# A change to a kernel

A Trainium2 kernel in Tile for eight cores. Each change is traced through the code before it is run; then its result is given, and at the end why.

## The inputs

From the reference program:

~~~python
D_MODEL = 1024
BATCH = 1
SEQ = 2048
DEPTH = 1
CHUNK = 64
Q_BLOCK = 128
D_MIX = D_MODEL
GDN_HEADS = 4
GDN_HEAD_DIM = 128
GDN_WIDTH = GDN_HEADS * GDN_HEAD_DIM
FOX_HEADS = 8
FOX_HEAD_DIM = (D_MIX - GDN_WIDTH) // FOX_HEADS
FOX_WIDTH = FOX_HEADS * FOX_HEAD_DIM
CONV_K = 4
DEEP_ALPHA = (2.0 * DEPTH) ** 0.25
DEEP_BETA = (8.0 * DEPTH) ** -0.25
LN_EPS = 1e-5
NORM_EPS = 1e-6
IN_SIZES = (3 * GDN_WIDTH, GDN_WIDTH, GDN_HEADS, GDN_HEADS,
            FOX_WIDTH, FOX_WIDTH, FOX_WIDTH, FOX_WIDTH, FOX_HEADS)
IN_COLS = sum(IN_SIZES)
kernel_name = "hymba_gdn_fox_deepnorm_layer"
_drawn_inputs = setup_float32
def setup_float32(seed: int = 0) -> dict:
    key = jax.random.key(0)
    ks = jax.random.split(key, 11)
    x = jax.random.normal(ks[0], (BATCH, SEQ, D_MODEL), jnp.float32)
    col_scale = np.concatenate([
        np.ones(2 * GDN_WIDTH), np.full(GDN_WIDTH, DEEP_BETA),
        np.ones(GDN_WIDTH + 2 * GDN_HEADS),
        np.ones(2 * FOX_WIDTH), np.full(FOX_WIDTH, DEEP_BETA),
        np.ones(FOX_WIDTH + FOX_HEADS)]).astype(np.float32)
    w_in = (jax.random.normal(ks[1], (DEPTH, D_MODEL, IN_COLS), jnp.float32)
            * (D_MODEL ** -0.5) * jnp.asarray(col_scale))
    conv_w = jax.random.normal(ks[2], (DEPTH, CONV_K, 3 * GDN_WIDTH), jnp.float32) * (CONV_K ** -0.5)
    a_log = jnp.log(jax.random.uniform(ks[3], (DEPTH, GDN_HEADS), jnp.float32, 1.0, 16.0))
    dt = jnp.exp(jax.random.uniform(ks[4], (DEPTH, GDN_HEADS), jnp.float32,
                                    float(np.log(1e-3)), float(np.log(1e-1))))
    dt_bias = dt + jnp.log(-jnp.expm1(-dt))
    gdn_norm_w = 1.0 + 0.1 * jax.random.normal(ks[5], (DEPTH, GDN_HEAD_DIM), jnp.float32)
    fox_f_bias = jax.random.uniform(ks[6], (DEPTH, FOX_HEADS), jnp.float32, 1.0, 4.0)
    w_out = (jax.random.normal(ks[7], (DEPTH, D_MIX, D_MODEL), jnp.float32)
             * (D_MIX ** -0.5) * DEEP_BETA)
    ln_g = 1.0 + 0.1 * jax.random.normal(ks[8], (DEPTH, D_MODEL), jnp.float32)
    ln_b = 0.1 * jax.random.normal(ks[9], (DEPTH, D_MODEL), jnp.float32)
    return {"x": x, "w_in": w_in, "conv_w": conv_w, "a_log": a_log, "dt_bias": dt_bias,
            "gdn_norm_w": gdn_norm_w, "fox_f_bias": fox_f_bias, "w_out": w_out,
            "ln_g": ln_g, "ln_b": ln_b}
def setup_float32(seed=0):
    import zlib
    import numpy as np
    out = dict(_drawn_inputs(seed))
    spreads = {}
    factors = {'fox_f_bias': 127.24}
    for name, (base, spread) in spreads.items():
        noise = np.random.default_rng([zlib.crc32(name.encode()), seed]).standard_normal(out[name].shape)
        drawn = base * np.exp(spread * noise) if base else spread * noise
        out[name] = __import__('jax').numpy.asarray(drawn.astype(out[name].dtype))
    for name, factor in factors.items():
        out[name] = (out[name] * factor).astype(out[name].dtype)
    return out
def setup_inputs():
    return {k: jnp.asarray(v).astype(jnp.bfloat16) for k, v in setup_float32(0).items()}
~~~

## The kernel

This version passes the check below. Parts that the changes do not touch are left out, as marked.

~~~python
import numpy as np
import ml_dtypes
from concourse import mybir
import concourse.bass as bass
A = mybir.AluOpType
F = mybir.ActivationFunctionType
X = mybir.AxisListType.X
bf = mybir.dt.bfloat16
f32 = mybir.dt.float32
i32 = mybir.dt.int32
GROUPS = [list(range(8))]
ALPHA = 2.0 ** 0.25
NEG = -1e30
def input_shard_spec():
    return {}
def _consts():
    i = np.arange(128)
    ident = np.eye(128)
    mT = np.where(i[:, None] > i[None, :], NEG, 0.0)
    mN = mT.T
    lev = []
    for b in (1, 2, 4, 8, 16, 32, 64):
# ... lines 23 to 28 left out
    tri = (i[:, None] <= i[None, :]) * 1.0
    cf = np.concatenate([tri, np.ones((128, 128))], axis=1)
    return cb.astype(ml_dtypes.bfloat16), cf.astype(np.float32)
def kernel(tc, ins, outs):
    nc = tc.nc
    V, S, G, T = nc.vector, nc.scalar, nc.gpsimd, nc.tensor
    x, w_in, w_out, out = ins["x"][0], ins["w_in"][0], ins["w_out"][0], outs[0][0]
    pid = nc.partition_id()
# ... lines 37 to 41 left out
    fl_d = nc.inline_tensor(np.tile(np.array([[0, 0, 0, 0, 1, 1, 1, 1]], np.float32), (128, 1)), name="fl_const")
    NCB = cb_np.shape[1]
    with tc.sbuf_pool(name="main", bufs=1) as P, tc.sbuf_pool(name="work", bufs=2) as W, tc.sbuf_pool(name="p1", bufs=3) as P1P, tc.psum_pool(name="psum", bufs=1) as PP:
        NB = {"g": 3, "fs": 2, "ft": 2, "fo": 1}
        def ps(dt=f32, tag="g"):
            return PP.tile([128, 512 if dt == f32 else 1024], dt, name="ps_" + tag, tag=tag, bufs=NB[tag])
        cyc = [0]
        def pse(dt=f32):
            cyc[0] += 1
            return ps(dt, ("g", "fs", "g", "ft", "g", "fs", "ft")[cyc[0] % 7])
        zt = P.tile([128, 512], bf, name="zt")
# ... lines 53 to 56 left out
        ep_cm = tc.sbuf_pool(name="early", bufs=1)
        EP = ep_cm.__enter__()
        def wcols(col, n):
            return w_in.rearrange("(k p) c -> p k c", p=128)[:, :, bass.ds(col, n)]
        wqk = EP.tile([128, 8, 128], bf, name="wqk")
        wvz = EP.tile([128, 8, 129], bf, name="wvz")
        wg = EP.tile([128, 8, 16], bf, name="wg")
        wz = EP.tile([128, 8, 130], bf, name="wz")
        wqkv = EP.tile([128, 8, 384], bf, name="wqkv")
        xT = EP.tile([128, 8, 2048], bf, name="xT")
        xo = EP.tile([128, 8, 1040], bf, name="xo")
        cb = P.tile([128, NCB], bf, name="cb")
        cf = P.tile([128, 256], f32, name="cf")
        flg = P.tile([128, 8], f32, name="flg")
        sc_b = P.tile([128, 3], bf, name="sc_b")
        crow = P.tile([4, 3, 128], bf, name="crow")
        nw = P.tile([128, 128], bf, name="nw")
        wo = P.tile([128, 8, 1024], bf, name="wo")
        xr = P.tile([128, 2, 1024], bf, name="xr")
        lng = P.tile([128, 1024], bf, name="lng")
        lnb = P.tile([128, 1024], bf, name="lnb")
        wgd = w_in.rearrange("(k p) c -> p k c", p=128)
        Q = nc.sync
        Q.dma_start(out=wqkv[:, :, 128:256], in_=wcols(512 + head * 128, 128))
        Q.dma_start_transpose(out=xo[:, :, 0:16], in_=x[bass.ds(half * 1008, 16), :])
        Q.dma_start_transpose(out=xo[:, :, 16:528], in_=x[bass.ds(half * 1024, 512), :])
        Q.dma_start(out=wg[:, :, 0:8], in_=wgd[:, :, 2048:2056])
        Q.dma_start(out=wg[:, :, 8:16], in_=wgd[:, :, 4104:4112])
        Q.dma_start(out=flg[:], in_=fl_d[:, :])
        Q.dma_start(out=wz[:, :, 0:128], in_=wcols(1536 + head * 128, 128))
        Q.dma_start(out=wqkv[:, :, 0:128], in_=wcols(head * 128, 128))
        Q.dma_start_transpose(out=xo[:, :, 528:1040], in_=x[bass.ds(half * 1024 + 512, 512), :])
        Q.dma_start(out=crow[:], in_=ins["conv_w"][0].rearrange("j (t c) -> j t c", t=3)[:, :, bass.ds(head * 128, 128)])
        Q.dma_start(out=cb[:, 0:384], in_=cb_d[:, 0:384])
        Q.dma_start(out=wqkv[:, :, 256:384], in_=wcols(1024 + head * 128, 128))
        Q.dma_start(out=sc_b[:, 0:1], in_=ins["a_log"][0:1, bass.ds(head, 1)].partition_broadcast(128))
        Q.dma_start(out=sc_b[:, 1:2], in_=ins["dt_bias"][0:1, bass.ds(head, 1)].partition_broadcast(128))
        Q.dma_start(out=sc_b[:, 2:3], in_=ins["fox_f_bias"][0:1, bass.ds(pid, 1)].partition_broadcast(128))
        Q.dma_start(out=cf[:], in_=cf_d[:, :])
        Q.dma_start(out=nw[:], in_=ins["gdn_norm_w"][0:1, :].partition_broadcast(128))
        Q.dma_start(out=wqk[:, :, 0:64], in_=wcols(2056 + pid * 64, 64))
        Q.dma_start(out=wqk[:, :, 64:128], in_=wcols(2568 + pid * 64, 64))
        Q.dma_start_transpose(out=xT[:, :, 0:512], in_=x[0:512, :])
        Q.dma_start(out=cb[:, 384:NCB], in_=cb_d[:, 384:NCB])
        Q.dma_start(out=wvz[:, :, 0:64], in_=wcols(3080 + pid * 64, 64))
        Q.dma_start(out=wvz[:, :, 64:128], in_=wcols(3592 + pid * 64, 64))
        for i in range(1, 4):
            Q.dma_start_transpose(out=xT[:, :, 512 * i:512 + 512 * i], in_=x[512 * i:512 * i + 512, :])
        Q.dma_start(out=wo[:], in_=w_out.rearrange("(k p) d -> p k d", p=128))
        for p in range(2):
            Q.dma_start(out=xr[:, p, :], in_=x[bass.ds(pid * 128 + 1024 * p, 128), :])
        Q.dma_start(out=lng[:], in_=ins["ln_g"][0:1, :].partition_broadcast(128))
        Q.dma_start(out=lnb[:], in_=ins["ln_b"][0:1, :].partition_broadcast(128))
        ident = cb[:, 0:128]
        maskT, maskN = cb[:, 128:256], cb[:, 256:384]
        m1, m1T = cb[:, 384:512], cb[:, 512:640]
        levm = [cb[:, 640 + 64 * l:704 + 64 * l] for l in range(6)]
        onesb = cb[:, 1024:1152]
        tri, onesf = cf[:, 0:128], cf[:, 128:256]
        sc = P.tile([128, 3], f32, name="sc")
        nega = P.tile([128, 1], f32, name="nega")
        nwh = P.tile([128, 128], bf, name="nwh")
        def rsqrt(dst, src, n):
            xs = W.tile([128, n], f32, name="rs_x", tag=f"rs_x{n}")
            y = W.tile([128, n], f32, name="rs_y", tag=f"rs_y{n}")
            t = W.tile([128, n], f32, name="rs_t", tag=f"rs_t{n}")
            V.tensor_copy(out=xs[:], in_=src)
            V.tensor_scalar(out=t[:].bitcast(i32), in0=xs[:].bitcast(i32), scalar1=1, scalar2=None, op0=A.logical_shift_right)
            V.tensor_scalar(out=y[:].bitcast(i32), in0=t[:].bitcast(i32), scalar1=-1.0, scalar2=1597463007.0, op0=A.mult, op1=A.add)
            for it in range(3):
                V.tensor_tensor(out=t[:], in0=y[:], in1=y[:], op=A.mult)
                V.scalar_tensor_tensor(out=t[:], in0=t[:], scalar=-0.5, in1=xs[:], op0=A.mult, op1=A.mult)
                V.scalar_tensor_tensor(out=(dst if it == 2 else y[:]), in0=t[:], scalar=1.5, in1=y[:], op0=A.add, op1=A.mult)
        qa = P.tile([128, 2048], bf, name="qa")
        ka = P.tile([128, 2048], bf, name="ka")
        G.memset(qa[64:128, :], 0.0)
        G.memset(ka[64:128, :], 0.0)
        G.memset(qa[64:67, :], 1.0)
        G.memset(ka[96:98, :], 1.0)
        vv = P.tile([128, 16, 65], bf, name="vv")
        G.memset(vv[:, :, 64:65], 2.0)
        zs = P.tile([128, 16, 64], bf, name="zs")
        yg24 = P.tile([128, 24], f32, name="yg24")
        def fox_proj(i):
            p_ = ps(tag="fs")
            for k in range(8):
                T.matmul(p_[:], lhsT=wqk[:, k, :], rhs=xT[:, k, 512 * i:512 + 512 * i], start=k == 0, stop=k == 7)
            S.activation(out=qa[0:64, 512 * i:512 * i + 512], in_=p_[0:64, :], func=F.Copy, scale=0.125)
            V.tensor_copy(out=ka[0:64, 512 * i:512 * i + 512], in_=p_[64:128, :])
        def fox_nat(t0, n):
            p_ = ps(tag="ft")
            for j in range(n):
                c0 = 128 * (t0 + j)
                for k in range(8):
                    T.matmul(p_[:, 129 * j:129 * j + 129], lhsT=xT[:, k, c0:c0 + 128], rhs=wvz[:, k, :], start=k == 0, stop=k == 7)
            pv = p_[:, 0:129 * n].rearrange("p (n c) -> p n c", c=129)
            V.tensor_copy(out=vv[:, t0:t0 + n, 0:64], in_=pv[:, :, 0:64])
            th = W.tile([128, 3, 64], bf, name="fth")
            S.activation(out=th[:, 0:n, :], in_=pv[:, :, 64:128], func=F.Tanh, scale=0.5)
            V.scalar_tensor_tensor(out=zs[:, t0:t0 + n, :], in0=th[:, 0:n, :], scalar=1.0, in1=pv[:, :, 64:128], op0=A.add, op1=A.mult)
            V.tensor_scalar(out=yg24[:, t0:t0 + n], in0=pv[:, :, 128], scalar1=sc[:, 2:3], scalar2=-1.0, op0=A.add, op1=A.mult)
        pre = EP.tile([128, 3, 1032], bf, name="pre")
        zn = P.tile([128, 8, 128], bf, name="zn")
        blog = P.tile([128, 8], f32, name="blog")
        def gproj(t, u, eng):
            p_ = pse()
            for k in range(8):
                T.matmul(p_[:], lhsT=wqkv[:, k, 128 * t:128 * t + 128], rhs=xo[:, k, 16 + 512 * u:528 + 512 * u], start=k == 0, stop=k == 7)
            if eng is S:
                S.activation(out=pre[:, t, 8 + 512 * u:520 + 512 * u], in_=p_[:], func=F.Copy)
            else:
                V.tensor_copy(out=pre[:, t, 8 + 512 * u:520 + 512 * u], in_=p_[:])
        def ghalo():
            p_ = pse()
            for t in range(3):
                for k in range(8):
                    T.matmul(p_[:, 8 * t:8 * t + 8], lhsT=wqkv[:, k, 128 * t:128 * t + 128], rhs=xo[:, k, 8:16], start=k == 0, stop=k == 7)
            V.tensor_copy(out=pre[:, :, 0:8], in_=p_[:, 0:24].rearrange("p (t c) -> p t c", c=8))
        def gnat(t0, n):
            p_ = pse()
            for j in range(n):
                for k in range(8):
                    T.matmul(p_[:, 130 * j:130 * j + 130], lhsT=xo[:, k, 16 + 128 * (t0 + j):144 + 128 * (t0 + j)], rhs=wz[:, k, :], start=k == 0, stop=k == 7)
            pv = p_[:, 0:130 * n].rearrange("p (n c) -> p n c", c=130)
            V.tensor_copy(out=blog[:, t0:t0 + n], in_=pv[:, :, 128])
            V.tensor_scalar(out=yg24[:, 16 + t0:16 + t0 + n], in0=pv[:, :, 129], scalar1=sc[:, 1:2], scalar2=None, op0=A.add)
            th = W.tile([128, 3, 128], bf, name="gth")
            S.activation(out=th[:, 0:n, :], in_=pv[:, :, 0:128], func=F.Tanh, scale=0.5)
            V.scalar_tensor_tensor(out=zn[:, t0:t0 + n, :], in0=th[:, 0:n, :], scalar=1.0, in1=pv[:, :, 0:128], op0=A.add, op1=A.mult)
        gproj(1, 0, V)
        V.tensor_copy(out=wz[:, :, 128:129], in_=wg[:, :, bass.ds(head, 1)])
        V.tensor_copy(out=wz[:, :, 129:130], in_=wg[:, :, bass.ds(head + 4, 1)])
        V.tensor_copy(out=wvz[:, :, 128:129], in_=wg[:, :, bass.ds(pid + 8, 1)])
        V.tensor_scalar(out=xo[:, :, 0:16], in0=xo[:, :, 0:16], scalar1=flg[:, bass.ds(pid, 1)], scalar2=None, op0=A.mult)
        V.tensor_copy(out=sc[:], in_=sc_b[:])
        S.activation(out=nega[:], in_=sc[:, 0:1], func=F.Exp)
        V.tensor_scalar(out=nega[:], in0=nega[:], scalar1=-1.0, scalar2=None, op0=A.mult)
# ... lines 194 to 199 left out
        beta = P.tile([128, 8], f32, name="beta")
        sp = P.tile([128, 24], f32, name="sp")
        tg_ = P.tile([128, 24], f32, name="tg_")
        spl = P.tile([128, 24, 3], bf, name="spl")
        r1 = P.tile([128, 24], f32, name="r1")
        def softplus(sl):
            V.scalar_tensor_tensor(out=tg_[:, sl], in0=yg24[:, sl], scalar=-1.0, in1=yg24[:, sl], op0=A.mult, op1=A.min)
            S.activation(out=tg_[:, sl], in_=tg_[:, sl], func=F.Exp)
            S.activation(out=tg_[:, sl], in_=tg_[:, sl], func=F.Ln, bias=1.0)
            V.scalar_tensor_tensor(out=sp[:, sl], in0=yg24[:, sl], scalar=0.0, in1=tg_[:, sl], op0=A.max, op1=A.add)
        def split3(sl, src):
            V.tensor_copy(out=spl[:, sl, 0], in_=src)
            V.tensor_tensor(out=r1[:, sl], in0=src, in1=spl[:, sl, 0], op=A.subtract)
            V.tensor_copy(out=spl[:, sl, 1], in_=r1[:, sl])
            V.tensor_tensor(out=r1[:, sl], in0=r1[:, sl], in1=spl[:, sl, 1], op=A.subtract)
            V.tensor_copy(out=spl[:, sl, 2], in_=r1[:, sl])
        S.activation(out=beta[:], in_=blog[:], func=F.Tanh, scale=0.5)
        V.tensor_scalar(out=beta[:], in0=beta[:], scalar1=0.5, scalar2=0.5, op0=A.mult, op1=A.add)
        softplus(slice(16, 24))
        V.tensor_scalar(out=sp[:, 16:24], in0=sp[:, 16:24], scalar1=nega[:, 0:1], scalar2=None, op0=A.mult)
        p_ = pse()
        T.matmul(p_[:, 0:8], lhsT=tri, rhs=sp[:, 16:24], start=True, stop=True)
        T.matmul(p_[:, 8:16], lhsT=onesf, rhs=sp[:, 16:24], start=True, stop=True)
        gcl = P.tile([128, 16], f32, name="gcl")
        V.tensor_copy(out=gcl[:], in_=p_[:, 0:16])
        gc, gl = gcl[:, 0:8], gcl[:, 8:16]
        split3(slice(16, 24), gc)
        bcrow = P.tile([3, 1024], bf, name="bcrow")
        p_ = pse(bf)
        for j in range(8):
            T.transpose(p_[0:3, 128 * j:128 * j + 128], spl[:, 16 + j, :], ident)
        S.activation(out=bcrow[:], in_=p_[0:3, :], func=F.Copy)
        eg = P.tile([128, 3, 8], f32, name="eg")
        V.tensor_copy(out=eg[:, 0:2, :], in_=gcl[:].rearrange("p (a c) -> p a c", a=2))
        V.tensor_tensor(out=eg[:, 2, :], in0=gl, in1=gc, op=A.subtract)
        S.activation(out=eg[:], in_=eg[:], func=F.Exp)
        ngc = P.tile([128, 8], f32, name="ngc")
        V.tensor_scalar(out=ngc[:], in0=gc, scalar1=-1.0, scalar2=None, op0=A.mult)
        cw = P.tile([128, 3, 4], f32, name="cw")
        p_ = pse(bf)
        for t in range(3):
            T.transpose(p_[:, 4 * t:4 * t + 4], crow[:, t, :], ident[0:4, 0:4])
        V.tensor_scalar(out=cw[:], in0=p_[:, 0:12].rearrange("p (t j) -> p t j", j=4), scalar1=0.5, scalar2=None, op0=A.mult)
        dg = EP.tile([128, 12, 128], bf, name="dg")
# ... lines 244 to 250 left out
        qkv = P.tile([128, 3, 1024], bf, name="qkv")
        sq = P.tile([128, 2, 1024], bf, name="sq")
        def conv(t, u):
# ... lines 254 to 257 left out
            th = W.tile([128, 512], bf, name="cth")
# ... lines 259 to 272 left out
        def norms(t):
            p_ = pse()
            for j in range(8):
                T.matmul(p_[:, j:j + 1], lhsT=sq[:, t, 128 * j:128 * j + 128], rhs=onesb[:, 0:1], start=True, stop=True)
            ss = P.tile([128, 8], f32, name=f"ss{t}")
            V.tensor_scalar(out=ss[:], in0=p_[:, 0:8], scalar1=1e-6, scalar2=None, op0=A.add)
            rn = P.tile([128, 8], f32, name=f"rn{t}")
            rsqrt(rn[:], ss[:], 8)
            return ss, rn
        ss, rk = norms(1)
        irk = P.tile([128, 8], f32, name="irk")
        V.tensor_tensor(out=irk[:], in0=ss[:], in1=rk[:], op=A.mult)
        av = P.tile([128, 8], f32, name="av")
        V.tensor_tensor(out=av[:], in0=rk[:], in1=rk[:], op=A.mult)
        V.tensor_tensor(out=av[:], in0=av[:], in1=beta[:], op=A.mult)
        khs = P.tile([128, 8], f32, name="khs")
        V.tensor_tensor(out=khs[:], in0=av[:], in1=eg[:, 2, :], op=A.mult)
        for i in range(4):
            fox_proj(i)
            fox_nat(4 * i, 3)
            fox_nat(4 * i + 3, 1)
        softplus(slice(0, 16))
        p_ = ps(tag="ft")
        T.matmul(p_[:, 0:16], lhsT=tri, rhs=sp[:, 0:16], start=True, stop=True)
        T.matmul(p_[:, 16:32], lhsT=onesf, rhs=sp[:, 0:16], start=True, stop=True)
        cum = P.tile([128, 32], f32, name="cum")
        V.tensor_copy(out=cum[:], in_=p_[:, 0:32])
        pre16 = P.tile([128, 16], f32, name="pre16")
        V.tensor_tensor_scan(out=pre16[:], data0=onesf[:, 0:16], data1=cum[:, 16:32], initial=0.0, op0=A.mult, op1=A.add)
        V.tensor_tensor(out=cum[:, 1:16], in0=cum[:, 1:16], in1=pre16[:, 0:15], op=A.add)
        split3(slice(0, 16), cum[:, 0:16])
        for g in range(4):
            p_ = ps(bf, tag="fs")
            for j in range(4):
                T.transpose(p_[0:3, 128 * j:128 * j + 128], spl[:, 4 * g + j, :], ident)
            S.activation(out=ka[64:67, 512 * g:512 * g + 512], in_=p_[0:3, 0:512], func=F.Copy)
        V.tensor_scalar(out=nwh[:], in0=nw[:], scalar1=0.5, scalar2=None, op0=A.mult)
        G.tensor_tensor(out=zn[:], in0=zn[:], in1=nwh[:].unsqueeze(1).to_broadcast([128, 8, 128]), op=A.mult)
        _, rnq = norms(0)
        rq = P.tile([128, 8], f32, name="rq")
        V.tensor_scalar(out=rq[:], in0=rnq[:], scalar1=128.0 ** -0.5, scalar2=None, op0=A.mult)
        qg = P.tile([128, 1024], bf, name="qg")
        E = P.tile([128, 8, 128], bf, name="E")
        Wv = P.tile([128, 8, 128], bf, name="Wv")
        Wk = P.tile([128, 8, 128], bf, name="Wk")
        Kh = P.tile([128, 8, 128], bf, name="Kh")
        ZI = P.tile([128, 8, 2, 128], bf, name="ZI")
        ZT = P.tile([128, 8, 128], bf, name="ZT")
        UT = P.tile([128, 2, 2, 4, 128], bf, name="UT")
        wTn = P.tile([128, 8, 128], bf, name="wTn")
        P1 = []
        for bt in range(2):
            c4 = slice(4 * bt, 4 * bt + 4)
            pe_ = ps()
            T.matmul(pe_[:], lhsT=onesb[0:3, :], rhs=bcrow[:, 512 * bt:512 * bt + 512], start=True, stop=True)
            ebc = W.tile([128, 512], bf, name="ebc")
# ... lines 329 to 347 left out
            for jj in range(2):
# ... lines 349 to 352 left out
                for j in range(2):
                    c = 4 * bt + 2 * jj + j
                    V.scalar_tensor_tensor(out=ZI[:, c, :, :], in0=pg[:, 256 * j:256 * j + 256].rearrange("p (a c) -> p a c", a=2), scalar=av[:, c:c + 1], in1=E[:, c, :].unsqueeze(1).to_broadcast([128, 2, 128]), op0=A.mult, op1=A.mult)
            pz = ps(bf)
            for j in range(4):
                T.transpose(pz[:, 128 * j:128 * j + 128], ZI[:, 4 * bt + j, 1, :], ident)
            S.activation(out=ZT[:, c4, :], in_=pz[:, 0:512].rearrange("p (n c) -> p n c", c=128), func=F.Copy)
            V.tensor_tensor(out=UT[:, bt, 0], in0=ZI[:, c4, 1, :], in1=m1.unsqueeze(1).to_broadcast([128, 4, 128]), op=A.mult)
            V.tensor_tensor(out=UT[:, bt, 0], in0=UT[:, bt, 0], in1=ident.unsqueeze(1).to_broadcast([128, 4, 128]), op=A.add)
            pz = ps(bf)
            for j in range(4):
                T.transpose(pz[:, 128 * j:128 * j + 128], UT[:, bt, 0, j, :], ident)
            S.activation(out=UT[:, bt, 1], in_=pz[:, 0:512].rearrange("p (n c) -> p n c", c=128), func=F.Copy)
        for l in range(6):
            b = 2 ** (l + 1)
            P1.append(P1P.tile([128, 8, 128], bf, name="P1", tag="P1"))
            G.memset(P1[l][:], 0.0)
            def cols(ap, hi):
                return ap.rearrange("p (n h b) -> p n h b", h=2, b=b)[:, :, hi, :]
            def cols4(bt):
                v = UT[:, bt]
                na = 2 if l < 5 else 1
                return bass.AP(v.tensor, v.offset + b, [list(v.ap[0]), [512 - b, na], [2 * b, 256 // b], [1, b]])
            for bt in range(2):
                p1 = ps()
                for j in range(4):
                    T.matmul(p1[:, 64 * j:64 * j + 64].rearrange("p (n b) -> p n b", b=b), lhsT=ZT[:, 4 * bt + j, :], rhs=cols(UT[:, bt, 0, j], 1), start=True, stop=True)
# ... lines 380 to 385 left out
                for j in range(4):
                    T.matmul(pu[:, 64 * j:64 * j + 64].rearrange("p (n b) -> p n b", b=b), lhsT=UT[:, bt, 1, j], rhs=cols(P1[l][:, 4 * bt + j], 1), start=False, stop=l == 5 and j == 3)
                if l < 5:
                    for j in range(4):
                        T.matmul(pu[:, 256 + 64 * j:320 + 64 * j].rearrange("p (n b) -> p n b", b=b), lhsT=P1[l][:, 4 * bt + j], rhs=cols(UT[:, bt, 1, j], 0), start=False, stop=j == 3)
                S.activation(out=cols4(bt), in_=pv, func=F.Copy)
        for bt in range(2):
            pw = ps()
            for j in range(4):
                c = 4 * bt + j
                T.matmul(pw[:, 128 * j:128 * j + 128], lhsT=Wk[:, c, :], rhs=UT[:, bt, 0, j], start=True, stop=True)
            S.activation(out=wTn[:, 4 * bt:4 * bt + 4, :], in_=pw[:].rearrange("p (n c) -> p n c", c=128), func=F.Copy, scale=-1.0)
        Sf = [P.tile([128, 256], f32, name=f"Sf{i}") for i in range(2)]
        Sb = [P.tile([128, 256], bf, name=f"Sb{i}") for i in range(2)]
        G.memset(Sf[0][:, 0:128], 0.0)
        V.tensor_copy(out=Sf[0][:, 128:256], in_=ident)
        V.tensor_copy(out=Sb[0][:], in_=Sf[0][:])
        ol = P.tile([128, 8, 128], f32, name="ol")
        oPT = P.tile([128, 8, 128], bf, name="oPT")
        for c in range(8):
            s0, s1 = c % 2, (c + 1) % 2
            pa = ps()
            T.matmul(pa[:, 0:256], lhsT=wTn[:, c, :], rhs=Sb[s0][:], start=True, stop=False)
            T.matmul(pa[:, 0:128], lhsT=UT[:, c // 4, 0, c % 4], rhs=Wv[:, c, :], start=False, stop=True)
            vt = W.tile([128, 256], bf, name="vt")
            S.activation(out=vt[:], in_=pa[:, 0:256], func=F.Copy)
# ... lines 412 to 423 left out
        sall = P.tile([128, 12, 128], bf, name="sall")
        G.memset(sall[:, 0:4, :], 0.0)
        with tc.collective(replica_groups=GROUPS, shared_outs=[sall[:, 4:12, :]], sems=1) as cc:
            (recv,) = cc.sems
            cc.remote_dma_broadcast_einops(sall[:, 4:12, :], Sb[0][:, 0:128], remote_sem=recv, repeat="R p f -> S p R f")
            cc.wait_inc(recv, 16, acquire=[sall[:, 4:12, :]])
        sA = P.tile([128, 128], bf, name="sA")
        V.tensor_copy(out=sA[:], in_=sall[:, bass.ds(pid, 1), :].rearrange("p a f -> p (a f)"))
        sso = P.tile([128, 8], f32, name="sso")
        for bt in range(2):
            po = ps()
            for j in range(4):
                T.matmul(po[:, 128 * j:128 * j + 128], lhsT=oPT[:, 4 * bt + j, :], rhs=sA[:], start=True, stop=True)
            V.tensor_tensor(out=ol[:, 4 * bt:4 * bt + 4, :], in0=ol[:, 4 * bt:4 * bt + 4, :], in1=po[:].rearrange("p (n c) -> p n c", c=128), op=A.add)
            for j in range(4):
                c = 4 * bt + j
                jk = W.tile([128, 128], bf, name="jk")
                S.activation(out=jk[:], in_=ol[:, c, :], func=F.Square, accum_out=sso[:, c:c + 1])
        rr = P.tile([128, 8], f32, name="rr")
        V.tensor_tensor(out=sso[:], in0=sso[:], in1=rq[:], op=A.mult)
        V.tensor_tensor(out=sso[:], in0=sso[:], in1=rq[:], op=A.mult)
        V.tensor_scalar(out=sso[:], in0=sso[:], scalar1=1.0 / 128, scalar2=1e-6, op0=A.mult, op1=A.add)
        rsqrt(rr[:], sso[:], 8)
        V.tensor_tensor(out=rr[:], in0=rr[:], in1=rq[:], op=A.mult)
        ygT = P.tile([128, 8, 128], bf, name="ygT")
        for bt in range(2):
            p_ = ps(bf)
            yg = W.tile([128, 4, 128], bf, name="yg")
            for j in range(4):
                c = 4 * bt + j
                V.scalar_tensor_tensor(out=yg[:, j, :], in0=ol[:, c, :], scalar=rr[:, c:c + 1], in1=zn[:, c, :], op0=A.mult, op1=A.mult)
                T.transpose(p_[:, 128 * j:128 * j + 128], yg[:, j, :], ident)
            V.tensor_copy(out=ygT[:, 4 * bt:4 * bt + 4, :], in_=p_[:, 0:512].rearrange("p (n c) -> p n c", c=128))
        rg = P.tile([128, 8, 128], bf, name="rg")
        with tc.collective(replica_groups=GROUPS, shared_outs=[rg[:]], sems=1) as cc:
            (recv,) = cc.sems
            cc.remote_dma_broadcast_einops(rg[:], ygT[:], remote_sem=recv, rearrange="R p S f -> S p R f")
            cc.wait_inc(recv, 16, acquire=[rg[:]])
        yfT = P.tile([64, 2048], bf, name="yfT")
        mx = P.tile([128, 16, 4], f32, name="mx")
        mm = P.tile([128, 16], f32, name="mm")
        msp = P.tile([128, 16, 2], bf, name="msp")
        def fox_max(tg):
            for i in range(4 * tg, 4 * tg + 4):
                nch = i // 4 + 1
                for ch in range(nch):
                    n = min(512, 128 * (i + 1) - 512 * ch)
                    last = ch == nch - 1
                    p_ = ps(tag="fs")
                    T.matmul(p_[:, 0:n], lhsT=qa[0:67, 128 * i:128 * i + 128], rhs=ka[0:67, 512 * ch:512 * ch + n], start=True, stop=not last)
                    if last:
                        T.matmul(p_[:, n - 128:n], lhsT=ident, rhs=maskN, start=False, stop=True)
                    V.tensor_reduce(out=mx[:, i, ch:ch + 1], in_=p_[:, 0:n], axis=X, op=A.max)
            gsl = slice(4 * tg, 4 * tg + 4)
            V.tensor_reduce(out=mm[:, gsl], in_=mx[:, gsl, 0:tg + 1], axis=X, op=A.max)
            V.tensor_scalar(out=msp[:, gsl, 0], in0=mm[:, gsl], scalar1=-1.0, scalar2=None, op0=A.mult)
            V.scalar_tensor_tensor(out=msp[:, gsl, 1], in0=mm[:, gsl], scalar=-1.0, in1=msp[:, gsl, 0], op0=A.mult, op1=A.subtract)
            p_ = ps(bf, tag="fo")
            for j in range(4):
                T.transpose(p_[0:2, 128 * j:128 * j + 128], msp[:, 4 * tg + j, :], ident)
            V.tensor_copy(out=qa[96:98, 512 * tg:512 * tg + 512], in_=p_[0:2, 0:512])
        def fox_att(tg):
            PT = L.tile([128, 12 + 4 * (tg % 2), 512], bf, name=f"PT{tg}", tag=f"PT{tg % 2}")
            for j in range(4 * tg + 4):
                t0 = max(0, 128 * (j - 4 * tg))
                p_ = ps(tag="ft")
                diag = j >= 4 * tg
                T.matmul(p_[:, t0:512], lhsT=ka[0:98, 128 * j:128 * j + 128], rhs=qa[0:98, 512 * tg + t0:512 * tg + 512], start=True, stop=not diag)
                if diag:
                    T.matmul(p_[:, t0:t0 + 128], lhsT=ident, rhs=maskT, start=False, stop=True)
                S.activation(out=PT[:, j, t0:512], in_=p_[:, t0:512], func=F.Exp)
            po = ps(tag="fo")
            for ii in range(4):
                i = 4 * tg + ii
                for j in range(i + 1):
                    T.matmul(po[:, 65 * ii:65 * ii + 65], lhsT=PT[:, j, 128 * ii:128 * ii + 128], rhs=vv[:, j, :], start=j == 0, stop=j == i)
            pv = po[:, 0:260].rearrange("p (n c) -> p n c", c=65)
            rl = W.tile([128, 4], f32, name="rl")
            V.reciprocal(out=rl[:], in_=pv[:, :, 64])
            y1 = W.tile([128, 4, 64], bf, name="y1")
            V.tensor_tensor(out=y1[:], in0=pv[:, :, 0:64], in1=rl[:].unsqueeze(2).to_broadcast([128, 4, 64]), op=A.mult)
            V.tensor_tensor(out=y1[:], in0=y1[:], in1=zs[:, 4 * tg:4 * tg + 4, :], op=A.mult)
            p_ = ps(bf, tag="fo")
            for ii in range(4):
                T.transpose(p_[0:64, 128 * ii:128 * ii + 128], y1[:, ii, :], ident)
            V.tensor_copy(out=yfT[:, 512 * tg:512 * tg + 512], in_=p_[0:64, 0:512])
        def finish(p):
            rf = P.tile([64, 8, 128], bf, name=f"rf{p}")
            with tc.collective(replica_groups=GROUPS, shared_outs=[rf[:]], sems=1) as cc:
                (recv,) = cc.sems
                cc.remote_dma_broadcast_einops(rf[:], yfT[:, 1024 * p:1024 * p + 1024].rearrange("p (s f) -> p s f", s=8), remote_sem=recv, rearrange="R p S f -> S p R f")
                cc.wait_inc(recv, 16, acquire=[rf[:]])
            rc = P.tile([128, 4, 128], bf, name=f"rc{p}")
            rv = rf[:].rearrange("p (j h) f -> p j h f", h=2)
            V.tensor_copy(out=rc[0:64, :, :], in_=rv[:, :, 0, :])
            V.tensor_copy(out=rc[64:128, :, :], in_=rv[:, :, 1, :])
            hr = L.tile([128, 1024], f32, name=f"hr{p}")
            st = P.tile([128, 2, 6], f32, name=f"st{p}")
            for d in range(2):
                p_ = ps()
                for k in range(8):
                    lt = rg[:, 4 * p + k, :] if k < 4 else rc[:, k - 4, :]
                    T.matmul(p_[:], lhsT=lt, rhs=wo[:, k, 512 * d:512 * d + 512], start=k == 0, stop=k == 7)
                V.scalar_tensor_tensor(out=hr[:, 512 * d:512 * d + 512], in0=xr[:, p, 512 * d:512 * d + 512], scalar=ALPHA, in1=p_[:], op0=A.mult, op1=A.add)
                V.bn_stats(out=st[:, d, :], in_=hr[:, 512 * d:512 * d + 512])
            mv = P.tile([128, 2], f32, name=f"mv{p}")
            V.bn_aggr(out=mv[:], in_=st[:].rearrange("p a b -> p (a b)"))
            V.tensor_scalar(out=mv[:, 1:2], in0=mv[:, 1:2], scalar1=1e-5, scalar2=None, op0=A.add)
            rs = P.tile([128, 2], f32, name=f"rsd{p}")
            rsqrt(rs[:, 0:1], mv[:, 1:2], 1)
            V.scalar_tensor_tensor(out=rs[:, 1:2], in0=mv[:, 0:1], scalar=-1.0, in1=rs[:, 0:1], op0=A.mult, op1=A.mult)
            ob = L.tile([128, 1024], bf, name=f"ob{p}")
            for d in range(2):
                sl = slice(512 * d, 512 * d + 512)
                S.activation(out=ob[:, sl], in_=hr[:, sl], func=F.Identity, scale=rs[:, 0:1], bias=rs[:, 1:2])
                V.tensor_tensor(out=ob[:, sl], in0=ob[:, sl], in1=lng[:, sl], op=A.mult)
                V.tensor_tensor(out=ob[:, sl], in0=ob[:, sl], in1=lnb[:, sl], op=A.add)
            og = L.tile([128, 8, 1024], bf, name=f"og{p}")
            with tc.collective(replica_groups=GROUPS, shared_outs=[og[:]], sems=1) as cc:
                (recv,) = cc.sems
                cc.remote_dma_broadcast_einops(og[:], ob[:], remote_sem=recv, repeat="R p f -> S p R f")
                cc.wait_inc(recv, 16, acquire=[og[:]])
            nc.sync.dma_start(out=out[1024 * p:1024 * p + 1024, :].rearrange("(r p) d -> p r d", p=128), in_=og[:])
        ep_cm.__exit__(None, None, None)
        l_cm = tc.sbuf_pool(name="late", bufs=1, reuse_waits="tile")
        L = l_cm.__enter__()
        fox_max(0)
        fox_max(1)
        fox_att(0)
        fox_max(2)
        fox_att(1)
        fox_max(3)
        fox_att(2)
        fox_att(3)
        finish(0)
        finish(1)
        l_cm.__exit__(None, None, None)
~~~

## The check

Each version is built for the chip and then run in the instruction-level simulator with its race detector on. The run must end, and the outputs must be finite and agree with the reference within bounds. A version can fail by a data race, a semaphore race, a deadlock, NaN or inf, wrong values, a read of memory that it has not written, or a refusal by the build. The simulator fills memory that was never written with NaN and refuses most reads of bytes that still belong to an earlier tile. Tile gives a tile its slot at its first write; tiles of one tag take their slots in the order in which the code first writes them, while other ready work may be reordered; a deadlock over slots is found when the kernel is built.

## Change 1, to the kernel above

~~~diff
--- before.py
+++ after.py
@@ -2,6 +2,8 @@
 import ml_dtypes
 from concourse import mybir
 import concourse.bass as bass
+from concourse.libnrt import PhysicalAddress
+from concourse.replica_groups import get_dma_mask_from_physical, logical_to_physical_core_id
 A = mybir.AluOpType
 F = mybir.ActivationFunctionType
 X = mybir.AxisListType.X
@@ -103,8 +105,8 @@
         for i in range(1, 4):
             Q.dma_start_transpose(out=xT[:, :, 512 * i:512 + 512 * i], in_=x[512 * i:512 * i + 512, :])
         Q.dma_start(out=wo[:], in_=w_out.rearrange("(k p) d -> p k d", p=128))
-        for p in range(2):
-            Q.dma_start(out=xr[:, p, :], in_=x[bass.ds(pid * 128 + 1024 * p, 128), :])
+        for q in range(4):
+            Q.dma_start(out=xr[64 * (q % 2):64 * (q % 2) + 64, q // 2, :], in_=x[bass.ds(pid * 64 + 512 * q, 64), :])
         Q.dma_start(out=lng[:], in_=ins["ln_g"][0:1, :].partition_broadcast(128))
         Q.dma_start(out=lnb[:], in_=ins["ln_b"][0:1, :].partition_broadcast(128))
         ident = cb[:, 0:128]
@@ -116,17 +118,17 @@
         sc = P.tile([128, 3], f32, name="sc")
         nega = P.tile([128, 1], f32, name="nega")
         nwh = P.tile([128, 128], bf, name="nwh")
-        def rsqrt(dst, src, n):
-            xs = W.tile([128, n], f32, name="rs_x", tag=f"rs_x{n}")
-            y = W.tile([128, n], f32, name="rs_y", tag=f"rs_y{n}")
-            t = W.tile([128, n], f32, name="rs_t", tag=f"rs_t{n}")
-            V.tensor_copy(out=xs[:], in_=src)
-            V.tensor_scalar(out=t[:].bitcast(i32), in0=xs[:].bitcast(i32), scalar1=1, scalar2=None, op0=A.logical_shift_right)
-            V.tensor_scalar(out=y[:].bitcast(i32), in0=t[:].bitcast(i32), scalar1=-1.0, scalar2=1597463007.0, op0=A.mult, op1=A.add)
+        def rsqrt(dst, src, n, r=slice(0, 128)):
+            xs = W.tile([128, n], f32, name="rs_x", tag=f"rs_x{n}")[r]
+            y = W.tile([128, n], f32, name="rs_y", tag=f"rs_y{n}")[r]
+            t = W.tile([128, n], f32, name="rs_t", tag=f"rs_t{n}")[r]
+            V.tensor_copy(out=xs, in_=src)
+            V.tensor_scalar(out=t.bitcast(i32), in0=xs.bitcast(i32), scalar1=1, scalar2=None, op0=A.logical_shift_right)
+            V.tensor_scalar(out=y.bitcast(i32), in0=t.bitcast(i32), scalar1=-1.0, scalar2=1597463007.0, op0=A.mult, op1=A.add)
             for it in range(3):
-                V.tensor_tensor(out=t[:], in0=y[:], in1=y[:], op=A.mult)
-                V.scalar_tensor_tensor(out=t[:], in0=t[:], scalar=-0.5, in1=xs[:], op0=A.mult, op1=A.mult)
-                V.scalar_tensor_tensor(out=(dst if it == 2 else y[:]), in0=t[:], scalar=1.5, in1=y[:], op0=A.add, op1=A.mult)
+                V.tensor_tensor(out=t, in0=y, in1=y, op=A.mult)
+                V.scalar_tensor_tensor(out=t, in0=t, scalar=-0.5, in1=xs, op0=A.mult, op1=A.mult)
+                V.scalar_tensor_tensor(out=(dst if it == 2 else y), in0=t, scalar=1.5, in1=y, op0=A.add, op1=A.mult)
         qa = P.tile([128, 2048], bf, name="qa")
         ka = P.tile([128, 2048], bf, name="ka")
         G.memset(qa[64:128, :], 0.0)
@@ -287,30 +289,6 @@
         V.tensor_tensor(out=av[:], in0=av[:], in1=beta[:], op=A.mult)
         khs = P.tile([128, 8], f32, name="khs")
         V.tensor_tensor(out=khs[:], in0=av[:], in1=eg[:, 2, :], op=A.mult)
-        for i in range(4):
-            fox_proj(i)
-            fox_nat(4 * i, 3)
-            fox_nat(4 * i + 3, 1)
-        softplus(slice(0, 16))
-        p_ = ps(tag="ft")
-        T.matmul(p_[:, 0:16], lhsT=tri, rhs=sp[:, 0:16], start=True, stop=True)
-        T.matmul(p_[:, 16:32], lhsT=onesf, rhs=sp[:, 0:16], start=True, stop=True)
-        cum = P.tile([128, 32], f32, name="cum")
-        V.tensor_copy(out=cum[:], in_=p_[:, 0:32])
-        pre16 = P.tile([128, 16], f32, name="pre16")
-        V.tensor_tensor_scan(out=pre16[:], data0=onesf[:, 0:16], data1=cum[:, 16:32], initial=0.0, op0=A.mult, op1=A.add)
-        V.tensor_tensor(out=cum[:, 1:16], in0=cum[:, 1:16], in1=pre16[:, 0:15], op=A.add)
-        split3(slice(0, 16), cum[:, 0:16])
-        for g in range(4):
-            p_ = ps(bf, tag="fs")
-            for j in range(4):
-                T.transpose(p_[0:3, 128 * j:128 * j + 128], spl[:, 4 * g + j, :], ident)
-            S.activation(out=ka[64:67, 512 * g:512 * g + 512], in_=p_[0:3, 0:512], func=F.Copy)
-        V.tensor_scalar(out=nwh[:], in0=nw[:], scalar1=0.5, scalar2=None, op0=A.mult)
-        G.tensor_tensor(out=zn[:], in0=zn[:], in1=nwh[:].unsqueeze(1).to_broadcast([128, 8, 128]), op=A.mult)
-        _, rnq = norms(0)
-        rq = P.tile([128, 8], f32, name="rq")
-        V.tensor_scalar(out=rq[:], in0=rnq[:], scalar1=128.0 ** -0.5, scalar2=None, op0=A.mult)
         qg = P.tile([128, 1024], bf, name="qg")
         E = P.tile([128, 8, 128], bf, name="E")
         Wv = P.tile([128, 8, 128], bf, name="Wv")
@@ -363,6 +341,26 @@
             for j in range(4):
                 T.transpose(pz[:, 128 * j:128 * j + 128], UT[:, bt, 0, j, :], ident)
             S.activation(out=UT[:, bt, 1], in_=pz[:, 0:512].rearrange("p (n c) -> p n c", c=128), func=F.Copy)
+        for i in range(4):
+            fox_nat(4 * i, 3)
+            fox_nat(4 * i + 3, 1)
+        softplus(slice(0, 16))
+        p_ = ps(tag="ft")
+        T.matmul(p_[:, 0:16], lhsT=tri, rhs=sp[:, 0:16], start=True, stop=True)
+        T.matmul(p_[:, 16:32], lhsT=onesf, rhs=sp[:, 0:16], start=True, stop=True)
+        cum = P.tile([128, 32], f32, name="cum")
+        V.tensor_copy(out=cum[:], in_=p_[:, 0:32])
+        pre16 = P.tile([128, 16], f32, name="pre16")
+        V.tensor_tensor_scan(out=pre16[:], data0=onesf[:, 0:16], data1=cum[:, 16:32], initial=0.0, op0=A.mult, op1=A.add)
+        V.tensor_tensor(out=cum[:, 1:16], in0=cum[:, 1:16], in1=pre16[:, 0:15], op=A.add)
+        split3(slice(0, 16), cum[:, 0:16])
+        for g in range(4):
+            p_ = ps(bf, tag="fs")
+            for j in range(4):
+                T.transpose(p_[0:3, 128 * j:128 * j + 128], spl[:, 4 * g + j, :], ident)
+            S.activation(out=ka[64:67, 512 * g:512 * g + 512], in_=p_[0:3, 0:512], func=F.Copy)
+        for i in range(4):
+            fox_proj(i)
         for l in range(6):
             b = 2 ** (l + 1)
             P1.append(P1P.tile([128, 8, 128], bf, name="P1", tag="P1"))
@@ -395,6 +393,11 @@
                 c = 4 * bt + j
                 T.matmul(pw[:, 128 * j:128 * j + 128], lhsT=Wk[:, c, :], rhs=UT[:, bt, 0, j], start=True, stop=True)
             S.activation(out=wTn[:, 4 * bt:4 * bt + 4, :], in_=pw[:].rearrange("p (n c) -> p n c", c=128), func=F.Copy, scale=-1.0)
+        V.tensor_scalar(out=nwh[:], in0=nw[:], scalar1=0.5, scalar2=None, op0=A.mult)
+        G.tensor_tensor(out=zn[:], in0=zn[:], in1=nwh[:].unsqueeze(1).to_broadcast([128, 8, 128]), op=A.mult)
+        _, rnq = norms(0)
+        rq = P.tile([128, 8], f32, name="rq")
+        V.tensor_scalar(out=rq[:], in0=rnq[:], scalar1=128.0 ** -0.5, scalar2=None, op0=A.mult)
         Sf = [P.tile([128, 256], f32, name=f"Sf{i}") for i in range(2)]
         Sb = [P.tile([128, 256], bf, name=f"Sb{i}") for i in range(2)]
         G.memset(Sf[0][:, 0:128], 0.0)
@@ -445,7 +448,7 @@
         V.tensor_scalar(out=sso[:], in0=sso[:], scalar1=1.0 / 128, scalar2=1e-6, op0=A.mult, op1=A.add)
         rsqrt(rr[:], sso[:], 8)
         V.tensor_tensor(out=rr[:], in0=rr[:], in1=rq[:], op=A.mult)
-        ygT = P.tile([128, 8, 128], bf, name="ygT")
+        ygT = P.tile([128, 8, 2, 64], bf, name="ygT")
         for bt in range(2):
             p_ = ps(bf)
             yg = W.tile([128, 4, 128], bf, name="yg")
@@ -453,29 +456,38 @@
                 c = 4 * bt + j
                 V.scalar_tensor_tensor(out=yg[:, j, :], in0=ol[:, c, :], scalar=rr[:, c:c + 1], in1=zn[:, c, :], op0=A.mult, op1=A.mult)
                 T.transpose(p_[:, 128 * j:128 * j + 128], yg[:, j, :], ident)
-            V.tensor_copy(out=ygT[:, 4 * bt:4 * bt + 4, :], in_=p_[:, 0:512].rearrange("p (n c) -> p n c", c=128))
+            V.tensor_copy(out=ygT[:, :, bt, :], in_=p_[:, 0:512].rearrange("p (s f) -> p s f", s=8))
         rg = P.tile([128, 8, 128], bf, name="rg")
         with tc.collective(replica_groups=GROUPS, shared_outs=[rg[:]], sems=1) as cc:
             (recv,) = cc.sems
-            cc.remote_dma_broadcast_einops(rg[:], ygT[:], remote_sem=recv, rearrange="R p S f -> S p R f")
+            cc.remote_dma_broadcast_einops(rg[:], ygT[:].rearrange("p s b f -> p s (b f)"), remote_sem=recv, rearrange="R p S f -> S p R f")
             cc.wait_inc(recv, 16, acquire=[rg[:]])
-        yfT = P.tile([64, 2048], bf, name="yfT")
+        yfT = [P.tile([64, 8, 2, 64], bf, name=f"yfT{p}") for p in range(2)]
+        rf = [P.tile([64, 8, 128], bf, name=f"rf{p}") for p in range(2)]
         mx = P.tile([128, 16, 4], f32, name="mx")
         mm = P.tile([128, 16], f32, name="mm")
         msp = P.tile([128, 16, 2], bf, name="msp")
         def fox_max(tg):
             for i in range(4 * tg, 4 * tg + 4):
-                nch = i // 4 + 1
+                nch = 1 if i < 8 else 2
+                n = 64 * (i + 1) // nch
                 for ch in range(nch):
-                    n = min(512, 128 * (i + 1) - 512 * ch)
                     last = ch == nch - 1
-                    p_ = ps(tag="fs")
-                    T.matmul(p_[:, 0:n], lhsT=qa[0:67, 128 * i:128 * i + 128], rhs=ka[0:67, 512 * ch:512 * ch + n], start=True, stop=not last)
+                    pA = ps(tag="fs")
+                    T.matmul(pA[:, 0:n], lhsT=qa[0:67, 128 * i:128 * i + 128], rhs=ka[0:67, 2 * n * ch:2 * n * ch + n], start=True, stop=i > 0)
+                    if i == 0:
+                        T.matmul(pA[:, 0:n], lhsT=ident, rhs=maskN[:, 0:n], start=False, stop=True)
+                    cp = W.tile([128, 512], bf, name="mcp")
+                    S.activation(out=cp[:, 0:n], in_=pA[:, 0:n], func=F.Copy)
+                    pB = ps(tag="fs")
+                    T.matmul(pB[:, 0:n], lhsT=qa[0:67, 128 * i:128 * i + 128], rhs=ka[0:67, 2 * n * ch + n:2 * n * ch + 2 * n], start=True, stop=not last)
                     if last:
-                        T.matmul(p_[:, n - 128:n], lhsT=ident, rhs=maskN, start=False, stop=True)
-                    V.tensor_reduce(out=mx[:, i, ch:ch + 1], in_=p_[:, 0:n], axis=X, op=A.max)
+                        d = min(n, 128)
+                        T.matmul(pB[:, n - d:n], lhsT=ident, rhs=maskN[:, 128 - d:128], start=False, stop=True)
+                    jm = W.tile([128, 512], bf, name="mjk")
+                    V.scalar_tensor_tensor(out=jm[:, 0:n], in0=pB[:, 0:n], scalar=-3e38, in1=cp[:, 0:n], op0=A.max, op1=A.max, accum_out=mx[:, i, ch:ch + 1])
             gsl = slice(4 * tg, 4 * tg + 4)
-            V.tensor_reduce(out=mm[:, gsl], in_=mx[:, gsl, 0:tg + 1], axis=X, op=A.max)
+            V.tensor_reduce(out=mm[:, gsl], in_=mx[:, gsl, 0:1 + tg // 2], axis=X, op=A.max)
             V.tensor_scalar(out=msp[:, gsl, 0], in0=mm[:, gsl], scalar1=-1.0, scalar2=None, op0=A.mult)
             V.scalar_tensor_tensor(out=msp[:, gsl, 1], in0=mm[:, gsl], scalar=-1.0, in1=msp[:, gsl, 0], op0=A.mult, op1=A.subtract)
             p_ = ps(bf, tag="fo")
@@ -506,55 +518,84 @@
             p_ = ps(bf, tag="fo")
             for ii in range(4):
                 T.transpose(p_[0:64, 128 * ii:128 * ii + 128], y1[:, ii, :], ident)
-            V.tensor_copy(out=yfT[:, 512 * tg:512 * tg + 512], in_=p_[0:64, 0:512])
-        def finish(p):
-            rf = P.tile([64, 8, 128], bf, name=f"rf{p}")
-            with tc.collective(replica_groups=GROUPS, shared_outs=[rf[:]], sems=1) as cc:
+            V.tensor_copy(out=yfT[tg // 2][:, :, tg % 2, :], in_=p_[0:64, 0:512].rearrange("p (s f) -> p s f", s=8))
+        ep_cm.__exit__(None, None, None)
+        l_cm = tc.sbuf_pool(name="late", bufs=1, reuse_waits="tile")
+        L = l_cm.__enter__()
+        def a2a(dst, src):
+            with tc.collective(replica_groups=GROUPS, shared_outs=[dst], sems=1) as cc:
                 (recv,) = cc.sems
-                cc.remote_dma_broadcast_einops(rf[:], yfT[:, 1024 * p:1024 * p + 1024].rearrange("p (s f) -> p s f", s=8), remote_sem=recv, rearrange="R p S f -> S p R f")
-                cc.wait_inc(recv, 16, acquire=[rf[:]])
-            rc = P.tile([128, 4, 128], bf, name=f"rc{p}")
-            rv = rf[:].rearrange("p (j h) f -> p j h f", h=2)
-            V.tensor_copy(out=rc[0:64, :, :], in_=rv[:, :, 0, :])
-            V.tensor_copy(out=rc[64:128, :, :], in_=rv[:, :, 1, :])
-            hr = L.tile([128, 1024], f32, name=f"hr{p}")
-            st = P.tile([128, 2, 6], f32, name=f"st{p}")
+                cc.remote_dma_broadcast_einops(dst, src, remote_sem=recv, rearrange="R p S f -> S p R f")
+                cc.wait_inc(recv, 16, acquire=[dst])
+        late = {}
+        def mix(p, lo, hi, ml):
+            if p not in late:
+                late[p] = (P.tile([128, 4, 128], bf, name=f"rc{p}"), L.tile([128, 1024], f32, name=f"hr{p}"), P.tile([128, 2, 6], f32, name=f"st{p}"),
+                           P.tile([128, 2], f32, name=f"mv{p}"), P.tile([128, 2], f32, name=f"rsd{p}"), L.tile([128, 1024], bf, name=f"ob{p}"))
+            rc, hr, st, mv, rs, ob = late[p]
+            rv = rf[p][:].rearrange("p (j h) f -> p j h f", h=2)
+            V.tensor_copy(out=rc[0:64, :, lo:hi], in_=rv[:, :, 0, lo:hi])
+            V.tensor_copy(out=rc[64:128, :, lo:hi], in_=rv[:, :, 1, lo:hi])
+            r = slice(lo, hi)
             for d in range(2):
                 p_ = ps()
                 for k in range(8):
-                    lt = rg[:, 4 * p + k, :] if k < 4 else rc[:, k - 4, :]
-                    T.matmul(p_[:], lhsT=lt, rhs=wo[:, k, 512 * d:512 * d + 512], start=k == 0, stop=k == 7)
-                V.scalar_tensor_tensor(out=hr[:, 512 * d:512 * d + 512], in0=xr[:, p, 512 * d:512 * d + 512], scalar=ALPHA, in1=p_[:], op0=A.mult, op1=A.add)
-                V.bn_stats(out=st[:, d, :], in_=hr[:, 512 * d:512 * d + 512])
-            mv = P.tile([128, 2], f32, name=f"mv{p}")
-            V.bn_aggr(out=mv[:], in_=st[:].rearrange("p a b -> p (a b)"))
-            V.tensor_scalar(out=mv[:, 1:2], in0=mv[:, 1:2], scalar1=1e-5, scalar2=None, op0=A.add)
-            rs = P.tile([128, 2], f32, name=f"rsd{p}")
-            rsqrt(rs[:, 0:1], mv[:, 1:2], 1)
-            V.scalar_tensor_tensor(out=rs[:, 1:2], in0=mv[:, 0:1], scalar=-1.0, in1=rs[:, 0:1], op0=A.mult, op1=A.mult)
-            ob = L.tile([128, 1024], bf, name=f"ob{p}")
+                    lt = rg[:, 4 * p + k, ml:hi] if k < 4 else rc[:, k - 4, ml:hi]
+                    T.matmul(p_[ml:hi, :], lhsT=lt, rhs=wo[:, k, 512 * d:512 * d + 512], start=k == 0, stop=k == 7)
+                V.scalar_tensor_tensor(out=hr[r, 512 * d:512 * d + 512], in0=xr[r, p, 512 * d:512 * d + 512], scalar=ALPHA, in1=p_[r, :], op0=A.mult, op1=A.add)
+                V.bn_stats(out=st[r, d, :], in_=hr[r, 512 * d:512 * d + 512])
+            V.bn_aggr(out=mv[r], in_=st[r].rearrange("p a b -> p (a b)"))
+            V.tensor_scalar(out=mv[r, 1:2], in0=mv[r, 1:2], scalar1=1e-5, scalar2=None, op0=A.add)
+            rsqrt(rs[r, 0:1], mv[r, 1:2], 1, r)
+            V.scalar_tensor_tensor(out=rs[r, 1:2], in0=mv[r, 0:1], scalar=-1.0, in1=rs[r, 0:1], op0=A.mult, op1=A.mult)
             for d in range(2):
                 sl = slice(512 * d, 512 * d + 512)
-                S.activation(out=ob[:, sl], in_=hr[:, sl], func=F.Identity, scale=rs[:, 0:1], bias=rs[:, 1:2])
-                V.tensor_tensor(out=ob[:, sl], in0=ob[:, sl], in1=lng[:, sl], op=A.mult)
-                V.tensor_tensor(out=ob[:, sl], in0=ob[:, sl], in1=lnb[:, sl], op=A.add)
-            og = L.tile([128, 8, 1024], bf, name=f"og{p}")
-            with tc.collective(replica_groups=GROUPS, shared_outs=[og[:]], sems=1) as cc:
+                S.activation(out=ob[r, sl], in_=hr[r, sl], func=F.Identity, scale=rs[r, 0:1], bias=rs[r, 1:2])
+                V.tensor_tensor(out=ob[r, sl], in0=ob[r, sl], in1=lng[r, sl], op=A.mult)
+                V.tensor_tensor(out=ob[r, sl], in0=ob[r, sl], in1=lnb[r, sl], op=A.add)
+        og = [L.tile([128, 8, 1024], bf, name=f"og{p}") for p in range(2)]
+        for p in range(2):
+            G.memset(og[p][:], 0.0)
+        def gather(p, lo, hi):
+            ob = late[p][5]
+            dst = og[p]
+            with tc.collective(replica_groups=GROUPS, shared_outs=[dst[lo:hi]], sems=1) as cc:
                 (recv,) = cc.sems
-                cc.remote_dma_broadcast_einops(og[:], ob[:], remote_sem=recv, repeat="R p f -> S p R f")
-                cc.wait_inc(recv, 16, acquire=[og[:]])
-            nc.sync.dma_start(out=out[1024 * p:1024 * p + 1024, :].rearrange("(r p) d -> p r d", p=128), in_=og[:])
-        ep_cm.__exit__(None, None, None)
-        l_cm = tc.sbuf_pool(name="late", bufs=1, reuse_waits="tile")
-        L = l_cm.__enter__()
+                for arm in tc.SwitchCoreId([mybir.EngineType.Pool], n=256):
+                    rank = arm.logical % 8
+                    if rank == 0:
+                        cc.wait_entry_barrier(synchronizes=[dst[lo:hi]])
+                        tot = 0
+                        for r_ in range(1, 8):
+                            src = logical_to_physical_core_id(arm.logical + r_, arm.node_id_4)
+                            tot += get_dma_mask_from_physical(src, arm.pa.phys).bit_count()
+                        cc.wait_inc(recv, tot, acquire=[dst[lo:hi]])
+                    else:
+                        tgt = logical_to_physical_core_id(arm.logical - rank, arm.node_id_4)
+                        pa = PhysicalAddress.from_phys(tgt, node_id=arm.node_id_4)
+                        cc.remote_dma(dst[lo:hi, rank, :], ob[lo:hi, :], remote_sem=recv, pid=pa.pnc, routing_id=pa.rid,
+                                      dma_engine_mask=get_dma_mask_from_physical(arm.pa.phys, tgt))
+            for q in range(2):
+                if lo <= 64 * q < hi:
+                    b = 2 * p + q
+                    w = slice(64 * q, 64 * q + 64)
+                    nc.sync.dma_start(out=out[512 * b:512 * b + 64, :], in_=ob[w, :])
+                    nc.sync.dma_start(out=out[512 * b + 64:512 * b + 512, :].rearrange("(r p) d -> p r d", p=64), in_=dst[w, 1:8, :])
         fox_max(0)
         fox_max(1)
         fox_att(0)
+        fox_att(1)
+        a2a(rf[0][:], yfT[0][:].rearrange("p s b f -> p s (b f)"))
         fox_max(2)
-        fox_att(1)
         fox_max(3)
         fox_att(2)
+        a2a(rf[1][:, :, 0:64], yfT[1][:, :, 0, :])
         fox_att(3)
-        finish(0)
-        finish(1)
+        a2a(rf[1][:, :, 64:128], yfT[1][:, :, 1, :])
+        mix(0, 0, 128, 0)
+        gather(0, 0, 128)
+        mix(1, 0, 64, 0)
+        gather(1, 0, 64)
+        mix(1, 64, 128, 0)
+        gather(1, 64, 128)
         l_cm.__exit__(None, None, None)
~~~

### Trace

1. Hunks in order.
- Two imports.
- `xr` loads become four 64-row loads.
- `rsqrt` gains a row slice `r`.
- The Fox block and the `zn`/`rq` block move down.
- `ygT` becomes [128, 8, 2, 64]; `yfT` and `rf` become lists of two.
- `fox_max` works on two PSUM halves (tag "fs"), with new W tiles `mcp` and `mjk`.
- `fox_att` writes `yfT[tg // 2]`.
- The early/late pool switch moves above new defs `a2a`, `mix`, `gather`.
- `finish` is gone; the final all-to-all broadcast becomes a gather to rank 0. `og` is zeroed first.
- The closing order changes.

2. Token ownership. Core s formerly held `pid * 128 + 1024 * p`; now `x[bass.ds(pid * 64 + 512 * q, 64), :]` goes to rows `64 * (q % 2)`, plane `q // 2`. For q=0 that is rows 0:64 of plane 0, for q=3 rows 64:128 of plane 1. `ygT[:, :, bt, :]` takes columns s*64+f of batch bt, so destination s gets tokens 512*bt+64*s+f of the source's half. In `rg`, column is 64*bt+f and source is `4 * p + k`, the same half p as before. `yfT[tg // 2][:, :, tg % 2, :]` gives token 512*tg+64*s+f. All three agree.

3. `rsqrt`. The slice yields access patterns on which `.bitcast(i32)` is called, as `t[:]` was. With the default r nothing changes. With r=64:128, `mv`, `rs`, `xs`, `y`, `t` all start at partition 64, so two-input vector operations keep one quadrant, which the Trainium skill's VectorE page asks for. Only rows written in the same call are read.

4. Moved blocks: who reads early? `fox_max` is the first printed reader of `qa`/`ka` after projection, and remains later. `spl[:, 0:16]`, `yg24[:, 0:16]` and `sp[:, 0:16]` are disjoint from the 16:24 columns. `rq` is next printed in the `sso` scaling, after its new place; `zn` is first read in the `yg` loop, also after. `sq` is a single-buffer main tile whose printed reader is `norms`. Lines 329 to 347 are left out; no guess is made about them. `xT`, `wqk`, `wvz` are read before `ep_cm.__exit__`.

5. `fox_max` key coverage. i=0: n=64, pA holds keys 0:64 with `maskN[:, 0:64]`, pB keys 64:128 with d=64 and `maskN[:, 64:128]`. i=1: n=128, pB is exactly the diagonal block. i=2: n=192, pB holds 192:384, mask on its last 128 columns, keys 256:384. i=7: n=512, one bank. i=8: nch=2, n=288; chunks cover 0:576 and 576:1152, which equals 128*9. i=15: n=512, four parts reach 2048. The mask lands on the diagonal block each time, and pA never needs it beyond i=0.

6. Accumulation flags. For i>0 pA starts and stops in one matmul; i=0 adds the mask with `start=False`. pB stops at the mask in the last chunk or at once otherwise. Each group has its own bank, so the zero-region rule in the Trainium skill's PSUM page is met. "fs" has two slots: pA is freed by the ScalarE copy, pB by the vector operation. The third request needs only pA's release, whose copy waits for nothing later. No cycle closes here.

7. Vector operation legality. `in0=pB` is PSUM, `in1=cp` is SBUF, so only one tensor input is PSUM. Output `jm` is bf16 in SBUF; the accumulator `mx` is fp32. Does `accum_out` reduce by max? Were it a sum, masked -1e30 terms would make `mm` enormously negative and `Exp` overflow. The skill says an op may also write out its accumulator, but not which operation this form folds with. Both ops are max, so a max fold is the natural reading; the question stays open as a risk. `mm` reads `0:1 + tg // 2`: one column for i<8, two for i≥8, all written.

8. Rounding of `cp` to bf16 changes the subtracted maximum slightly. The same `-mm` enters every numerator and the denominator column of `vv`, so it cancels. With `fox_f_bias` multiplied by 127.24 the decays are nearly zero, so scores stay modest and the shift is harmless.

9. Space. Growth is `mcp` and `mjk`: 2 tags × 2 slots × 1024 = 4096 bytes. The late pool stays at 12288+16384+8192+4096+32768 = 73728. Visible tiles come to roughly 199 KiB against about 208 KiB usable; left-out tiles prevent a total. No refusal is shown.

10. `a2a`. `rf[1][:, :, 0:64]` and `rf[1][:, :, 64:128]` are disjoint columns from disjoint `yfT[1]` planes. Each collective has its own `recv` and waits for 16 with an acquire on its slice. `mix(1, 0, 64, 0)` reads columns 0:64 only.

11. `mix(1, 64, 128, 0)` multiplies all 128 columns. Are `rc` columns 0:64 present? The preceding `mix(1, 0, 64, 0)` wrote them into the same `late[1]` tile. Rows 64:128 of `p_` are read and full M=128 was written. `st`, `hr`, `ob` rows are disjoint. For M=64, `p_[0:64, :]` is written and `r` reads just that.

12. `gather` counts. Rank 0 sums mask bits over the seven sources with `(src, arm.pa.phys)`; sender r uses `(arm.pa.phys, tgt)` with tgt at logical minus rank, the same pair. The established broadcast waits 16 for eight senders, consistent with two increments per sender; for the gather the code computes the count from the mask bits. Each sender fills slot `rank`, 1 to 7.

13. Is the remote write ordered after the `og` memset? Rank 0 names the bytes in `wait_entry_barrier(synchronizes=[dst[lo:hi]])`. Senders show no explicit wait, nor did the broadcast calls; whether `remote_dma` carries the sender side is builder behaviour not printed. The output DMA reads slots 1:8 after `acquire`, and slot 0 is bypassed through `ob`.

14. Output rows. Block b=2p+q: `512 * b` takes rank 0's `ob`, and the next 448 rows are seven slots of 64. Four blocks cover 2048 rows. Ranks 1 to 7 write their own rows at rank 0's place and memset zeros elsewhere: finite and initialised, but not the answer there. If every core's output were compared this would be wrong values. The check as printed does not say which core's output is compared; the rank test and zero fill point to rank 0.

15. Weighing. No printed line yields a certain fault: indices, masks, layouts and counts close. The riskiest new access is the remote write into `og` on rank 0; its arrival is closed by `wait_inc(recv, tot, acquire=...)`. Open risks are wrong values from the non-zero ranks' outputs, then the fold of `accum_out`, then ordering on the senders' side. The forecast is a pass.

Verdict before the run: it passes the check (chance of passing: 69 in 100).

### Result

The version produced NaN or inf.

~~~text
concourse.bass_interp.WorkerFailure: Worker process crashed during simulation: 1 (exit code 1), 2 (exit code 1), 3 (exit code 1), 4 (exit code 1), 5 (exit code 1), 6 (exit code 1), 7 (exit code 1), 8 (exit code 1)
Worker 1 raised bass_rust.NonfiniteError: dt.float32@ps_ft_1492_set:[[512, 128], [1, 512]]_acted has 7999 nonfinite elements, 12.20550537109375%
(The other workers' errors are in this exception's `raised`, and on stderr.)
~~~

## Why change 1 failed

Another version passed the same check. Against the failing version (the hunks that bear on the fault; 2 others are left out):

~~~diff
--- before.py
+++ after.py
@@ -469,25 +469,17 @@
         msp = P.tile([128, 16, 2], bf, name="msp")
         def fox_max(tg):
             for i in range(4 * tg, 4 * tg + 4):
-                nch = 1 if i < 8 else 2
-                n = 64 * (i + 1) // nch
+                nch = i // 4 + 1
                 for ch in range(nch):
+                    n = min(512, 128 * (i + 1) - 512 * ch)
                     last = ch == nch - 1
-                    pA = ps(tag="fs")
-                    T.matmul(pA[:, 0:n], lhsT=qa[0:67, 128 * i:128 * i + 128], rhs=ka[0:67, 2 * n * ch:2 * n * ch + n], start=True, stop=i > 0)
-                    if i == 0:
-                        T.matmul(pA[:, 0:n], lhsT=ident, rhs=maskN[:, 0:n], start=False, stop=True)
-                    cp = W.tile([128, 512], bf, name="mcp")
-                    S.activation(out=cp[:, 0:n], in_=pA[:, 0:n], func=F.Copy)
-                    pB = ps(tag="fs")
-                    T.matmul(pB[:, 0:n], lhsT=qa[0:67, 128 * i:128 * i + 128], rhs=ka[0:67, 2 * n * ch + n:2 * n * ch + 2 * n], start=True, stop=not last)
+                    p_ = ps(tag="fs")
+                    T.matmul(p_[:, 0:n], lhsT=qa[0:67, 128 * i:128 * i + 128], rhs=ka[0:67, 512 * ch:512 * ch + n], start=True, stop=not last)
                     if last:
-                        d = min(n, 128)
-                        T.matmul(pB[:, n - d:n], lhsT=ident, rhs=maskN[:, 128 - d:128], start=False, stop=True)
-                    jm = W.tile([128, 512], bf, name="mjk")
-                    V.scalar_tensor_tensor(out=jm[:, 0:n], in0=pB[:, 0:n], scalar=-3e38, in1=cp[:, 0:n], op0=A.max, op1=A.max, accum_out=mx[:, i, ch:ch + 1])
+                        T.matmul(p_[:, n - 128:n], lhsT=ident, rhs=maskN, start=False, stop=True)
+                    V.tensor_reduce(out=mx[:, i, ch:ch + 1], in_=p_[:, 0:n], axis=X, op=A.max)
             gsl = slice(4 * tg, 4 * tg + 4)
-            V.tensor_reduce(out=mm[:, gsl], in_=mx[:, gsl, 0:1 + tg // 2], axis=X, op=A.max)
+            V.tensor_reduce(out=mm[:, gsl], in_=mx[:, gsl, 0:tg + 1], axis=X, op=A.max)
             V.tensor_scalar(out=msp[:, gsl, 0], in0=mm[:, gsl], scalar1=-1.0, scalar2=None, op0=A.mult)
             V.scalar_tensor_tensor(out=msp[:, gsl, 1], in0=mm[:, gsl], scalar=-1.0, in1=msp[:, gsl, 0], op0=A.mult, op1=A.subtract)
             p_ = ps(bf, tag="fo")
~~~

The deciding instruction is `V.scalar_tensor_tensor(... op0=A.max, op1=A.max, accum_out=mx[:, i, ch:ch + 1])`. The count in the message shows that `accum_out` adds the n results; it does not keep their maximum.

Take i = 0, n = 64. In query row r < 64 every pB key is masked, and pA is masked for c > r. So 63 - r of the 64 maxima are about -1e30. `mx`, and so `mm`, becomes about -(63 - r)·1e30, and `msp` puts +(63 - r)·1e30 into `qa[96:98]`.

`fox_att(0)`, j = 0, then applies `Exp` to a full 128 × 512 "ft" tile. For queries 0 to 61 even a masked key stays near +1e30 or above, so 62 × 128 = 7936 elements overflow. For query 62 the mask cancels the shift, and only its 63 unmasked keys overflow. 7936 + 63 = 7999, exactly the reported number.

Hunk 1 returns to `V.tensor_reduce(... op=A.max)` on each score tile. That is a cure. The count in the message shows how this VectorE accumulator folds.

On a chip that adds in the same way the run is harmed too: `PT` would hold infinities that go into the products with `vv`. The message shows overflowed values, not a checker's rule.

The trace in hindsight. Step 7 went wrong. It noted that with a sum "masked -1e30 terms would make `mm` enormously negative and `Exp` overflow", which is the failure itself, then set it aside because "a max fold is the natural reading". Nothing printed supported that reading: the call names `op0` and `op1` for the elements and no operation for the accumulator.

The only other `accum_out` in the printed code, `S.activation(... func=F.Square, accum_out=sso[:, c:c + 1])`, must be a sum, since `sso` is then scaled by 1/128. The skill's ScalarE tables page also says that engine's accumulator adds. Neither proves the VectorE form, but both pointed against the assumption.

Step 8 rested on the same assumption when it called the shift harmless, and step 15 fell with it in ranking the fold below the ranks' outputs. The message says nothing of that suspicion, non-zero ranks writing zeros: the run stopped at `Exp` in `fox_att(0)`, before any output was compared. The space, mask and slot counts in steps 5, 9 and 12 hold.

To carry over. When a change replaces a max reduction by an elementwise max with `accum_out`, establish which operation the accumulator folds with, and run a row that holds masked -1e30 entries through a sum before accepting it.
